# A change to a kernel

A Trainium2 kernel in Tile. Each change is traced through the code before it is run; then its result is given, and at the end why.

## The inputs

From the reference program:

~~~python
D_MODEL = 1024
BATCH = 1
SEQ = 256
DEPTH = 1
HEAD_DIM = 64
Q_BLOCK = 128
A_HEADS = 4
IDX_HEADS = 4
IDX_DIM = 32
DSA_TOPK = 256
B_HEADS = 4
N_NSA_KV = 6
CMP_BLOCK = 32
CMP_STRIDE = 16
CMP_HIDDEN = 256
SLC_BLOCK = 64
SLC_TOPN = 16
WINDOW = 512
FORCE_SCORE = 1e9
C_HEADS = 4
C_VDIM = 2 * HEAD_DIM
N_BUCKETS = 32
MAX_DISTANCE = 128
N_BIAS_HEADS = A_HEADS + B_HEADS + C_HEADS
N_EXPERTS = 32
TOP_K = 4
D_FF = D_MODEL
SWIGLU_LIMIT = 7.0
SWIGLU_ALPHA = 1.702
DN_ALPHA = (2 * DEPTH) ** 0.25
DN_BETA = (8 * DEPTH) ** -0.25
LN_EPS = 1e-5
A_W = A_HEADS * HEAD_DIM
B_W = B_HEADS * HEAD_DIM
C_W = C_HEADS * C_VDIM
IN_SIZES = (A_HEADS * HEAD_DIM, HEAD_DIM, HEAD_DIM,
            IDX_HEADS * IDX_DIM, IDX_DIM, IDX_HEADS,
            B_HEADS * HEAD_DIM, N_NSA_KV * HEAD_DIM, 3 * B_HEADS,
            C_HEADS * 2 * HEAD_DIM, C_HEADS * 2 * HEAD_DIM, C_W,
            3 * D_MODEL)
D_IN = sum(IN_SIZES)
kernel_name = "hybrid_dsa_nsa_diff_moe_deepnorm_adaln"
def setup_inputs(seed: int = 0) -> dict:
    key = jax.random.key(seed)
    ks = jax.random.split(key, 32)
    L, D = DEPTH, D_MODEL
    cmp_in = CMP_BLOCK * HEAD_DIM
    return {
        "x": _normal(ks[0], (BATCH, SEQ, D), 1.0),
        "c": _normal(ks[1], (BATCH, D), 1.0),
        "rel_bias": _normal(ks[2], (N_BUCKETS, N_BIAS_HEADS), 0.5),
        "mod_attn_w": _normal(ks[3], (L, D, 3 * D), 0.1 * D ** -0.5),
        "mod_attn_b": _normal(ks[4], (L, 3 * D), 0.02),
        "w_in": _normal(ks[5], (L, D, D_IN), D ** -0.5),
        "cmp_pos": _normal(ks[6], (L, 2, CMP_BLOCK, HEAD_DIM), 0.1),
        "cmp_w1": _normal(ks[7], (L, 2, cmp_in, CMP_HIDDEN), cmp_in ** -0.5),
        "cmp_w2": _normal(ks[8], (L, 2, CMP_HIDDEN, HEAD_DIM), CMP_HIDDEN ** -0.5),
        "diff_lambda": _normal(ks[9], (L, 4, HEAD_DIM), 0.1),
        "diff_norm_g": 1.0 + _normal(ks[10], (L, C_VDIM), 0.02),
        "w_branch_a": _normal(ks[11], (L, A_W, D), A_W ** -0.5),
        "w_branch_b": _normal(ks[12], (L, B_W, D), B_W ** -0.5),
        "w_branch_c": _normal(ks[13], (L, C_W, D), C_W ** -0.5),
        "w_out": _normal(ks[14], (L, D, D), DN_BETA * D ** -0.5),
        "ln1_g": 1.0 + _normal(ks[15], (L, D), 0.02),
        "ln1_b": _normal(ks[16], (L, D), 0.02),
        "mod_ffn_w": _normal(ks[17], (L, D, 3 * D), 0.1 * D ** -0.5),
        "mod_ffn_b": _normal(ks[18], (L, 3 * D), 0.02),
        "router_w": _normal(ks[19], (L, D, N_EXPERTS), D ** -0.5),
        "router_b": _normal(ks[20], (L, N_EXPERTS), 0.01),
        "exp_w_gu": _normal(ks[21], (L, N_EXPERTS, D, 2 * D_FF), D ** -0.5),
        "exp_b_gu": _normal(ks[22], (L, N_EXPERTS, 2 * D_FF), 0.02),
        "exp_w_down": _normal(ks[23], (L, N_EXPERTS, D_FF, D), DN_BETA * D_FF ** -0.5),
        "exp_b_down": _normal(ks[24], (L, N_EXPERTS, D), 0.02),
        "ln2_g": 1.0 + _normal(ks[25], (L, D), 0.02),
        "ln2_b": _normal(ks[26], (L, D), 0.02),
    }
def setup_inputs(seed=0):
    import zlib
    import numpy as np
    out = dict(_drawn_inputs(seed))
    spreads = {}
    factors = {'cmp_pos': 3.288,
     'diff_lambda': 5.356,
     'diff_norm_g': 6.158,
     'router_b': 4.155,
     'exp_b_gu': 8.0,
     'exp_b_down': 6.38,
     'ln2_g': 2.801,
     'ln2_b': 2.803}
    for name, (base, spread) in spreads.items():
        noise = np.random.default_rng([zlib.crc32(name.encode()), seed]).standard_normal(out[name].shape)
        drawn = base * np.exp(spread * noise) if base else spread * noise
        out[name] = __import__('jax').numpy.asarray(drawn.astype(out[name].dtype))
    for name, factor in factors.items():
        out[name] = (out[name] * factor).astype(out[name].dtype)
    return out
~~~

## The kernel

This version passes the check below. Parts that the changes do not touch are left out, as marked.

~~~python
import math
from contextlib import ExitStack
import numpy as np
import concourse.bass as bass
import concourse.tile as tile
from concourse import mybir
F32 = mybir.dt.float32
F32R = mybir.dt.float32r
I32 = mybir.dt.int32
AF = mybir.ActivationFunctionType
OP = mybir.AluOpType
AX = mybir.AxisListType
S = 256
D = 1024
NE = 32
LAM_INIT = 0.2
ALPHA = 2.0 ** 0.25
EPS = 1e-5
NEG = -1e30
# ... lines 20 to 32 stand in the diff
    p = np.arange(128)[:, None]
    j = np.arange(128)[None, :]
    parts = [
        ("ident", (p == j)),
        ("upper", (p < j)),
# ... lines 38 to 44 stand in the diff
        ("iota32", np.arange(32)[None, :] + 0 * p),
        ("key", 31 - np.arange(32)[None, :] + np.maximum(FIXED - np.arange(32)[None, :], 0) * 1e6 + 0 * p),
# ... lines 47 to 53 stand in the diff
    for early in (False, True):
        at, arrays = 0, []
        for name, a in parts:
            if (name in first) == early:
                a = np.asarray(a, np.float32)
                CONSTS[name] = (early, at, a.shape[1])
                at += a.shape[1]
                arrays.append(a)
        groups.append(np.ascontiguousarray(np.concatenate(arrays, 1)))
    return groups
def _buckets():
    v = np.arange(384)
# ... lines 66 to 70 left out
    one = np.zeros((33, 384), np.float32)
# ... lines 72 to 74 left out
class Stream:
    def __init__(self, nc, pool, ahead):
        self.nc, self.pool, self.ahead = nc, pool, ahead
        self.todo, self.highs, self.lows, self.parts, self.at = [], 0, 0, {}, {}
        self.extra, self.big, self.count, self.turn = None, None, 0, True
# ... lines 80 to 83 left out
    def slot(self, lasting=False):
# ... lines 85 to 92 left out
        for pool, tag, bufs in ((self.pool, "raw", RAW_BUFS), (self.pool, "hi", 4), (self.pool, "lo", LOW_BUFS),
                                (self.extra, "raw2", RAW_MORE)):
# ... lines 95 to 104 left out
    def add(self, key, get, n=2048, whole=()):
        self.at[key] = len(self.todo)
        self.todo.append((key, get, n, whole))
    def high(self, last):
        while self.highs <= min(last, 2 * len(self.todo) - 1):
            half = self.highs
            u, s = divmod(half, 2)
            key, get, n, whole = self.todo[u]
# ... lines 113 to 115 left out
            src = self.raw(self.cur[s] if isinstance(self.cur, tuple) else self.cur[:, s * m:(s + 1) * m])[:, :m]
# ... lines 117 to 122 left out
    def low(self, last):
        while self.lows <= min(last, self.highs - 1):
            part = self.parts[self.lows]
            src, hi, _, m = part
# ... lines 127 to 135 left out
    def use(self, key, s):
        h = 2 * self.at[key] + s
        if self.extra is None:
            self.ensure(h + self.ahead)
        src, hi, lo, m = self.parts.pop(h)
        if hi is None:
            return lambda a, w: src[:, a:a + w]
        return lambda a, w: (hi[:, a:a + w], lo[:, a:a + w])
def body(tc, A, taps=None):
    nc = tc.nc
    ctx = ExitStack()
    V, ACT, PE, POOL = nc.vector, nc.scalar, nc.tensor, nc.gpsimd
    with ctx:
        wp = ctx.enter_context(tc.tile_pool(name="w", bufs=1))
        cp = ctx.enter_context(tc.tile_pool(name="const", bufs=1))
        psp = ctx.enter_context(tc.tile_pool(name="ps", bufs=8, space=bass.MemoryType.PSUM))
        dp = ctx.enter_context(tc.tile_pool(name="dram", bufs=1, space=bass.MemoryType.DRAM))
        ctx.enter_context(tc.manual_schedule(engines={mybir.EngineType.PE, mybir.EngineType.SP, mybir.EngineType.Pool}))
        W = Stream(nc, wp, 3)
        def ps():
            return psp.tile([128, 512], F32, tag="b", name="b")
        def mm(out, x, w, start, stop, **kw):
            PE.matmul(out, x, w, start=start, stop=stop, skip_group_check=True, **kw)
        def mm3(out, w, xh, xl, start, stop):
            mm(out, w[0], xh, start, False)
            mm(out, w[1], xh, False, False)
            mm(out, w[0], xl, False, stop)
        def mm3b(out, xh, xl, w, start, stop):
# ... lines 164 to 178 stand in the diff
        def C(name, rows=128):
            early, at, n = CONSTS[name]
            return (cst1 if early else cst)[:rows, at:at + n]
# ... lines 182 to 184 left out
        pp = cp.tile([128, 2, 64], F32, name="pp")
        cnt = cp.tile([128, 32], F32, name="cnt")
        def s8(shape, name, dt=F32):
            return cp.tile(shape, dt, tag="s8", name=name, bufs=6)
        g2d = dp.tile([1, D], F32, name="g2d")
        modd = dp.tile([2, D], F32, name="modd")
        p1 = ExitStack()
        with p1:
# ... lines 193 to 298 left out
            def lam_begin():
                for e in range(2):
                    V.tensor_tensor_reduce(out=dj, in0=dl[:, e * 128:e * 128 + 64],
                                           in1=dl[:, e * 128 + 64:e * 128 + 128],
                                           scale=1.0, scalar=0.0, op0=OP.mult, op1=OP.add, accum_out=lam[:, e:e + 1])
# ... lines 304 to 553 left out
                def begin():
                    state["a"] = s4("acc")
                    nc.sync.dma_start(out=state["a"], in_=A["bias0"][bias_row])
                def half(n):
                    r = W.raw(A["modg"][r0 + n // 2][:, (n % 2) * D:(n % 2 + 1) * D])
                    V.scalar_tensor_tensor(state["a"], r, scol[:, n:n + 1],
                                           state["a"], op0=OP.mult, op1=OP.add)
# ... lines 561 to 606 left out
            class Map:
                def __init__(self, qb, base, kt, bt):
                    self.qb, self.base, self.kt, self.bt = qb, base, kt, bt
# ... lines 610 to 625 left out
                def weigh(self):
                    V.reciprocal(self.sm, self.sm)
                    self.factor()
# ... lines 629 to 637 left out
            class PairMap(Map):
                def __init__(self, qb, e, kt, bt, v, o, first, last, gate, k):
                    super().__init__(qb, 64 * e, kt, bt)
                    self.e, self.v, self.o, self.first, self.last, self.gate, self.k = e, v, o, first, last, gate, k
# ... lines 642 to 654 left out
                def finish(self):
                    if self.last:
                        o = self.o["b"]
                        ACT.activation(oh[:, self.k], o[:, 0:256], AF.Copy)
                        V.tensor_sub(ol[:, self.k], o[:, 0:256], oh[:, self.k].bitcast(F32))
            oc = []
            class First(Map):
# ... lines 662 to 665 left out
                finish = product
            class Second(Map):
                def __init__(self, other, h, *args):
                    super().__init__(*args)
                    self.other, self.h = other, h
# ... lines 671 to 682 left out
                def finish(self):
                    pass
            bias = {1: bias_tile(1), 0: bias_tile(0)}
# ... lines 686 to 718 left out
            def step_of(step):
# ... lines 720 to 722 left out
                def weigh():
                    if 0 <= step - 1 < n_maps:
                        maps[step - 1].weigh()
# ... lines 726 to 738 left out
                def out():
                    nonlocal pending
                    if pending is not None:
                        gate_out(pending)
                        pending = None
                def finish():
                    if 0 <= step - 4 < n_maps:
                        maps[step - 4].finish()
                def gate():
                    nonlocal pending
                    if halves:
                        u, s = halves.pop(0)
                        gate_half(u, s)
                        if s == 1:
                            pending = u
                def rows():
                    for _ in range(1 + (step % 3 == 0)):
                        row_task()
                weigh()
                ensure()
                out()
                gate()
                transposes()
                scores()
                rows()
                product()
                finish()
            with tc.manual_schedule(engines={mybir.EngineType.DVE, mybir.EngineType.Activation}):
# ... lines 767 to 773 stand in the diff
                    yb[dq] = [ps(), ps(), ps()]
                w = W.use(("br", dq), s)
                for g, (k0, k1) in enumerate(((0, 2), (2, 4), (4, 8))):
# ... lines 777 to 783 left out
            def rest(n):
# ... lines 785 to 867 left out
            h2 = s8([128, 2, D], "h2")
# ... lines 869 to 949 left out
            mm(b[:, 64:96], C("ones"), mask[:, 0], True, False)
            mm(b[:, 64:96], C("ones"), mask[:, 1], False, True)
            warm(4)
            V.tensor_mul(ex, ex, mask)
            V.tensor_reduce(es, ex, axis=AX.X, op=OP.add)
            V.reciprocal(es, es)
            V.tensor_tensor(pp[:, :, 32:64], ex, es[:, :, None].to_broadcast([128, 2, 32]), OP.mult)
            V.scalar_tensor_tensor(pp[:, :, 0:32], b[:, 0:64].rearrange("p (i e) -> p i e", i=2), -BIG, mask,
                                   op0=OP.add, op1=OP.mult)
            V.tensor_copy(cnt, b[:, 64:96])
        mp = ctx.enter_context(tc.tile_pool(name="moe", bufs=1, reuse_waits="tile"))
# ... lines 961 to 982 stand in the diff
        def run(table, t):
            for f in table.pop(t, []):
                f()
# ... lines 986 to 1093 stand in the diff
                w = W.use((self.key, u), s)
                if u < 8:
                    c, kh = divmod(u, 2)
                    if kh == 0 and s == 0:
                        self.b = ps()
# ... lines 1099 to 1108 stand in the diff
                    if kh == 0 and s == 0:
                        self.y[n] = ps()
                    y = self.y[n]
                    for k2 in range(2):
                        a = slice((2 * s + k2) * 128, (2 * s + k2 + 1) * 128)
                        mm(y, self.act[kh][:, a], w(k2 * 512, 512), (kh, s, k2) == (0, 0, 0), (kh, s, k2) == (1, 1, 1))
                    if kh == 1 and s == 1:
# ... lines 1116 to 1135 stand in the diff
                at(side, t, high)
                at(side, t + 1, low)
                def scatter():
                    for i in range(2):
# ... lines 1140 to 1146 stand in the diff
                    return
                w = [W.use((self.key, v), s) for s in range(2)]
                X = self.G.x(self.slot)
                if v < 8:
                    f, r = divmod(v, 4)
                    if r == 0:
                        self.b = ps()
# ... lines 1154 to 1163 stand in the diff
                    if r == 0:
                        self.y = ps()
                    for k2 in range(2):
                        c = 2 * (r % 2) + k2
                        for e in range(2):
                            mm(self.y[64 * e:64 * e + 64], self.act[r // 2][:, c * 64:c * 64 + 64], w[e](k2 * 512, 512),
                               r + k2 == 0, r + k2 == 4, tile_position=(0, 64 * e))
                    if r == 3:
                        self.leave()
            def part(self, f, b):
                t = self.t0 + 8 * f + 8
# ... lines 1175 to 1211 stand in the diff
                W.high(base + t + AHEAD)
                run(side, t)
                run(last, t)
# ... lines 1215 to 1252 stand in the diff
            kj = pq[:, 0]
            V.scalar_tensor_tensor(key, cnt, 32.0, C("key"), op0=OP.mult, op1=OP.add)
            V.scalar_tensor_tensor(kj, key, 1.0, C("id32"), op0=OP.mult, op1=OP.mult, accum_out=kcol[:, 0:1])
# ... lines 1256 to 1270 stand in the diff
            mm(b[0:1, 32:64], kcol[0:32, 0:1], perm[0:32], True, True)
            z = ps()
            for i in range(2):
# ... lines 1274 to 1280 stand in the diff
        def sort_3():
            for s in range(2):
                b = ps()
                rows = slice(32 * s, 32 * s + 32)
                for i in range(2):
                    mm(b[:, i * 32:i * 32 + 32], ppT[rows, i * 128:(i + 1) * 128], perm[rows], True, True,
                       tile_position=(32 * s, 0))
# ... lines 1288 to 1297 stand in the diff
        def sort_4():
            bdn = acc_bias[0]
            for i in range(2):
                for n in range(2):
                    mm(acc[i][n], ppT[32:64, i * 128:(i + 1) * 128], bdn[32:64, n * 512:(n + 1) * 512], False, False,
                       tile_position=(32, 0))
        acc_bias = []
        at(first, 35, load_4)
# ... lines 1306 to 1341 stand in the diff
            nc.sync.dma_start(out=r[0:8], in_=A["rows"])
            nc.sync.dma_start(out=r[8:9], in_=g2d)
        def spread_row(j, n):
            b = ps()
            mm(b, C("ident", 9)[:, j:j + 1].to_broadcast([9, 128]), spread_rows["in"][0:9, n * 512:(n + 1) * 512],
# ... lines 1347 to 1350 left out
            def out():
                for i in range(2):
                    x = xr[:, i, n * 512:(n + 1) * 512]
                    V.tensor_tensor(x, x, b, op)
# ... lines 1355 to 1360 left out
        def plan_rows(t, f, *args):
            at(turn, t, lambda: at(side, t + 2, f(*args)))
        end = 24 * len(experts)
        at(first, 60, load_rows)
        at(first, end - 30, load_rows)
        for n in range(2):
            plan_rows(64 + 4 * n, first_norm, n, 4, OP.mult)
            plan_rows(66 + 4 * n, first_norm, n, 5, OP.add)
            for m, j in enumerate((6, 7, 8)):
                plan_rows(end - 26 + 6 * n + 2 * m, keep_row, j, n)
        sweep(experts, end, 2 * W.at[0, 0])
        lng, lnb, g2 = (spread_rows[j] for j in (6, 7, 8))
# ... lines 1373 to 1385 stand in the diff
        halves = (slice(0, 512), slice(512, 1024))
        def add(i, n):
            r, c = rr[i], halves[n]
            V.tensor_mul(r[:, c], acc[i][n], g2[:, c])
            V.scalar_tensor_tensor(r[:, c], xr[:, i, c], ALPHA, r[:, c], op0=OP.mult, op1=OP.add,
                                   accum_out=st[i][:, n:n + 1])
        def spread(i):
            V.tensor_scalar(mv[i][:, 0:1], st[i][:, 0:1], st[i][:, 1:2], -1.0 / D, op0=OP.add, op1=OP.mult)
            ACT.activation(junk[i], rr[i], AF.Square, bias=mv[i][:, 0:1], accum_out=mv[i][:, 1:2])
            ACT.activation(rs[i][:, 0:1], mv[i][:, 1:2], AF.Sqrt, bias=eps[:], scale=1.0 / D)
        def finish(i, n, queue):
            r = rr[i][:, halves[n]]
            V.scalar_tensor_tensor(r, r, mv[i][:, 0:1], lng[:, halves[n]], op0=OP.add, op1=OP.mult)
            V.scalar_tensor_tensor(r, r, rs[i][:, 0:1], lnb[:, halves[n]], op0=OP.mult, op1=OP.add)
            queue.dma_start(out=A["out"][i][:, halves[n]], in_=r)
# ... lines 1401 to 1408 left out
        ACT.activation(r, r, AF.Identity, bias=rs[0][:, 1:2], scale=rs[0][:, 0:1])
# ... lines 1410 to 1439 left out
    at = np.cumsum([0, 256, 64, 64, 128, 32, 4, 256, 384, 12, 512, 512, 512, 3072])
# ... lines 1441 to 1483 left out
~~~

## The check

Each version is built for the chip and then run in the instruction-level simulator with its race detector on. The run must end, and the outputs must be finite and agree with the reference within bounds. A version can fail by a data race, a semaphore race, a deadlock, NaN or inf, wrong values, a read of memory that it has not written, or a refusal by the build. The simulator fills memory that was never written with NaN and refuses most reads of bytes that still belong to an earlier tile. Tile gives a tile its slot at its first write; tiles of one tag take their slots in the order in which the code first writes them, while other ready work may be reordered; a deadlock over slots is found when the kernel is built.

## Change 1, to the kernel above

~~~diff
--- before.py
+++ after.py
@@ -20,13 +20,13 @@
 TAKEN = -3e38
 BIG = 1000.0
 CAP = 128
-HALF = 64
 FIXED = 2
-WIDE = 8
+WIDE = 9
+NARROW = 18
 RAW_BUFS = 10
 LOW_BUFS = 4
 RAW_MORE = 11
-PAIRS = 3
+PAIRS = 4
 AHEAD = 4
 CONSTS = {}
 def _constants():
@@ -38,7 +38,6 @@
         ("ones", np.ones((128, 128))),
         ("fold16", (p % 16 == np.arange(16)[None, :])),
         ("iota", np.where(j < CAP, j - BIG, 0.0) + 0 * p),
-        ("iota64", np.arange(64)[None, :] - BIG + 0 * p),
         ("diag", np.where(j <= p, 0.0, NEG)),
         ("cmp0", np.where(16 * np.arange(32)[None, :] + 31 <= p, 0.0, NEG)),
         ("cmp1", np.where((16 * np.arange(32)[None, :] + 31 <= p + 128) & (np.arange(32)[None, :] < 15), 0.0, NEG)),
@@ -47,7 +46,6 @@
         ("swap", (j == (p + 64) % 128)),
         ("id32", (p % 32 == np.arange(32)[None, :])),
         ("row", p),
-        ("side", (p // 64 == np.arange(2)[None, :])),
     ]
     first = ("upper", "fold16", "diag", "cmp0", "cmp1", "swap")
     groups = []
@@ -164,15 +162,19 @@
             mm(out, xh, w[0], start, False)
             mm(out, xh, w[1], False, False)
             mm(out, xl, w[0], False, stop)
-        def add_units(key, half, wide):
-            def get(u):
-                if wide:
-                    return half(u, 0), half(u, 1)
-                if u < 8:
-                    f, r = divmod(u, 4)
-                    return tuple(half(4 * f + 2 * up + r // 2, r % 2) for up in range(2))
-                r = u - 8
-                return tuple(half(8 + 2 * (r // 2) + n, r % 2) for n in range(2))
+        def add_units(key, half, slots):
+            def get(v):
+                if slots == 128:
+                    return half(v, 0), half(v, 1)
+                if slots == 64:
+                    f, r = divmod(v, 4)
+                    if f < 2:
+                        return tuple(half(4 * f + 2 * up + r // 2, r % 2) for up in range(2))
+                    return tuple(half(8 + 2 * (r // 2) + n, r % 2) for n in range(2))
+                r, pair = divmod(v, 2)
+                if r < 4:
+                    return tuple(half(4 * pair + 2 * up + r // 2, r % 2) for up in range(2))
+                return tuple(half(8 + 2 * f + pair, r - 4) for f in range(2))
             for u in range(12):
                 W.add((key, u), lambda u=u: get(u), whole=(0, 1))
         cst = cp.tile([128, A["cst"].shape[1]], F32, name="cst")
@@ -767,7 +769,7 @@
                 for step in range(n_maps + 4):
                     step_of(step)
             for p in range(FIXED):
-                add_units(p, lambda u, s, p=p: A["wexp"][p, u][:, s * D:(s + 1) * D], False)
+                add_units(p, lambda u, s, p=p: A["wexp"][p, u][:, s * D:(s + 1) * D], 64)
             yb, mt = {}, {}
             def branch_half(dq, s):
                 if s == 0:
@@ -961,22 +963,17 @@
         W.extra, W.big, W.count = mp, s8, RAW_BUFS
         def t2k(name, bufs, dt=F32):
             return mp.tile([128, 512], dt, tag=name, name=name, bufs=bufs)
-        bgr = W.slot()
-        bgu = mp.tile([128, D], F32R, name="bgu")
-        for s in range(4):
-            nc.sync.dma_start(out=bgr[32 * s:32 * s + 32, :], in_=A["bgu"][s // 2])
-        def choose(sel, src, p, past, engine=POOL):
+        bgu = W.slot()
+        for e in range(2):
+            nc.sync.dma_start(out=bgu[32 * e:32 * e + 32], in_=A["bgu"][e])
+        def choose(sel, src, p, slots, past, engine=POOL):
             for i in range(2):
+                out = sel[:, i].rearrange("p (r j) -> p r j", j=slots)
+                iota = C("iota")[:, None, 0:slots].to_broadcast([128, 128 // slots, slots])
                 if past:
-                    engine.tensor_scalar(sel[:, i], C("iota"), src[:, i, p:p + 1], -float(past), op0=OP.subtract,
-                                         op1=OP.is_equal)
+                    engine.tensor_scalar(out, iota, src[:, i, p:p + 1], -float(past), op0=OP.subtract, op1=OP.is_equal)
                 else:
-                    engine.tensor_scalar(sel[:, i], C("iota"), src[:, i, p:p + 1], None, op0=OP.is_equal)
-        def choose_64(sel, src, p, engine=POOL):
-            for i in range(2):
-                engine.tensor_scalar(sel[:, i].rearrange("p (r j) -> p r j", r=2),
-                                   C("iota64")[:, None, :].to_broadcast([128, 2, 64]), src[:, i, p:p + 1], None,
-                                   op0=OP.is_equal)
+                    engine.tensor_scalar(out, iota, src[:, i, p:p + 1], None, op0=OP.is_equal)
         first, side, last, turn = {}, {}, {}, {}
         def at(table, t, f):
             table.setdefault(t, []).append(f)
@@ -986,108 +983,84 @@
         class Group:
             def __init__(self, src, members, past=0):
                 self.src, self.members, self.past = src, members, past
-                self.wide = [s for s, (p, wide) in enumerate(members) if wide]
-                self.narrow = [s for s, (p, wide) in enumerate(members) if not wide]
-                self.pickN = {}
-                self.width = 128 * len(self.wide) + 64 * len(self.narrow)
+                self.width = sum(n for p, n in members)
             def x(self, s):
-                a = 128 * s if s in self.wide else 128 * len(self.wide) + 64 * self.narrow.index(s)
-                return self.X[:, :, a:a + (128 if s in self.wide else 64)]
+                a = sum(n for p, n in self.members[:s])
+                return self.X[:, :, a:a + self.members[s][1]]
             def choose(self, engine=POOL):
                 self.X = mp.tile([128, 8, 192], F32, tag="X", name="X", bufs=2)
-                self.sel = mp.tile([128, 2, 256], F32R, tag="sel", name="sel", bufs=1)
+                self.sel = mp.tile([128, 2, 256], F32, tag="sel", name="sel", bufs=1)
                 self.selT = mp.tile([128, 2, 256], F32R, tag="selT", name="selT", bufs=1)
                 self.wsl = mp.tile([128, 2], F32, tag="wsl", name="wsl", bufs=2)
-                for s, (p, wide) in enumerate(self.members):
-                    sel = self.sel[:, :, 128 * s:128 * s + 128]
-                    if wide:
-                        choose(sel, self.src, p, self.past, engine)
-                    else:
-                        choose_64(sel, self.src, p, engine)
-            def biases(self):
-                for s in self.narrow:
-                    p = self.members[s][0]
-                    self.pickN[s] = mp.tile([128, 128], F32R, tag="pickN", name="pickN", bufs=4)
-                    POOL.tensor_copy(self.pickN[s].rearrange("p (e s) -> p e s", e=2),
-                                     pick[:, :, p:p + 1].to_broadcast([128, 2, 64]))
-            def gather(self, t, c2, s):
-                tok = (tokh, tokl)[s]
-                nw, nn = len(self.wide), len(self.narrow)
-                width = self.width
+                for s, (p, n) in enumerate(self.members):
+                    choose(self.sel[:, :, 128 * s:128 * s + 128], self.src, p, n, self.past, engine)
+            def gather(self, t, c2):
                 b = ps()
+                n = self.members[0][1]
                 for c in range(2):
                     for i in range(2):
-                        sel = self.sel[:, i, 0:width]
-                        if nn == 2:
-                            sel = self.sel[:, i].rearrange("p (s j) -> p s j", s=2)[:, :, 0:64]
-                        mm(b[:, c * width:(c + 1) * width], tok[:, i, (2 * c2 + c) * 128:(2 * c2 + c + 1) * 128],
-                           sel, i == 0, i == 1)
-                bv = b[:, 0:2 * width].rearrange("p (c w) -> p c w", c=2)
-                k = slice(2 * c2, 2 * c2 + 2)
-                def out():
-                    x = self.X[:, k, 0:width]
-                    if s == 0:
-                        ACT.activation(x, bv, AF.Copy)
-                    else:
-                        V.tensor_add(x, bv, x)
-                at(side, t + 2, out)
-            def w(self, i, p):
-                return (pqw if self.src is pq else ppw)[:, i, p]
+                        sel = self.sel[:, i, 0:self.width]
+                        if len(self.members) == 2 and n < 128:
+                            sel = self.sel[:, i].rearrange("p (s j) -> p s j", s=2)[:, :, 0:n]
+                        mm(b[:, c * self.width:(c + 1) * self.width],
+                           h2[:, i, (2 * c2 + c) * 128:(2 * c2 + c + 1) * 128], sel, i == 0, i == 1)
+                at(side, t + 2, lambda: ACT.activation(
+                    self.X[:, 2 * c2:2 * c2 + 2, 0:self.width],
+                    b[:, 0:2 * self.width].rearrange("p (c w) -> p c w", c=2), AF.Copy))
             def slots(self, t):
                 n = len(self.members)
                 b = ps()
                 for s in range(n):
                     for i in range(2):
                         PE.transpose(b[:, s * 256 + i * 128:s * 256 + i * 128 + 128],
-                                     self.sel[:, i, s * 128:s * 128 + 128].bitcast(F32), C("ident"))
+                                     self.sel[:, i, s * 128:s * 128 + 128], C("ident"))
                 at(side, t + 2, lambda: ACT.activation(
                     self.selT[:, 0:n], b[:, 0:n * 256].rearrange("p (s t) -> p s t", s=n), AF.Copy))
             def weights(self, t):
+                w = pqw if self.src is pq else ppw
                 n = len(self.members)
                 b = ps()
-                for s, (p, wide) in enumerate(self.members):
+                for s, (p, _) in enumerate(self.members):
                     for i in range(2):
-                        mm(b[:, 2 * s:2 * s + 2], self.sel[:, i, s * 128:s * 128 + 128], self.w(i, p), i == 0, i == 1)
-                at(side, t + 2, lambda: V.tensor_reduce(self.wsl[:, 0:n], b[:, 0:2 * n].rearrange("p (s r) -> p s r", s=n),
-                                                        axis=AX.X, op=OP.add))
+                        mm(b[:, s:s + 1], self.sel[:, i, s * 128:s * 128 + 128], w[:, i, p:p + 1], i == 0, i == 1)
+                at(side, t + 2, lambda: V.tensor_copy(self.wsl[:, 0:n], b[:, 0:n]))
             def now(self):
                 self.choose()
-                self.biases()
                 for c2 in range(4):
-                    for s in range(2):
-                        self.gather(-2, c2, s)
-                        run(side, 0)
+                    self.gather(-2, c2)
+                    run(side, 0)
                 self.slots(-2)
                 self.weights(-2)
                 run(side, 0)
-            def plan(self, t, gathers, rest):
-                at(side, t, self.choose)
-                at(side, t, self.biases)
-                for n, x in enumerate(gathers):
-                    at(turn, x, lambda x=x, n=n: self.gather(x, n // 2, n % 2))
-                at(turn, rest, lambda: self.slots(rest))
-                at(turn, rest + 2, lambda: self.weights(rest + 2))
+            def plan(self, t):
+                at(side, t - 4, self.choose)
+                for c2 in range(4):
+                    at(turn, t + 1 + 6 * c2, lambda c2=c2: self.gather(t + 1 + 6 * c2, c2))
+                at(turn, t + 29, lambda: self.slots(t + 29))
+                at(turn, t + 31, lambda: self.weights(t + 31))
         acc = []
         class Expert:
-            def __init__(self, G, slot, key, pick, t0):
-                self.G, self.slot, self.key, self.pick, self.t0 = G, slot, key, pick, t0
-                self.gm, self.th, self.act, self.y = {}, {}, {}, {}
-            def gate(self, f, v, width, t):
-                gm, th = self.gm[f], self.th[f] = t2k("gm", 1), t2k("th", 1)
-                def begin():
-                    V.tensor_scalar(gm[:, :width], v, 7.0, None, op0=OP.min)
-                    ACT.activation(th[:, :width], gm[:, :width], AF.Tanh, scale=0.851)
-                at(side, t, begin)
-                at(side, t + 2, lambda: V.scalar_tensor_tensor(gm[:, :width], th[:, :width], 1.0, gm[:, :width],
-                                                               op0=OP.add, op1=OP.mult))
+            def __init__(self, G, slot, key, t0):
+                self.G, self.slot, self.key, self.t0 = G, slot, key, t0
+                self.place = G.members[slot][0]
+                self.act, self.y = {}, {}
+            def clipped(self, v, z, bias, gate):
+                shape = [128, z.shape[1], z.shape[2]]
+                V.tensor_tensor(v, z, bias[:, :, None].to_broadcast(shape), OP.add)
+                if gate:
+                    V.tensor_scalar(v, v, 7.0, None, op0=OP.min)
+                else:
+                    V.tensor_scalar(v, v, 7.0, -7.0, op0=OP.min, op1=OP.max)
             def weigh(self, y):
                 wsl = self.G.wsl[:, self.slot:self.slot + 1]
                 yh, yl = t2k("yh", 2, F32R), t2k("yl", 1, F32R)
                 return (yh, yl, lambda: ACT.activation(yh, y, AF.Copy, scale=wsl),
                         lambda: V.scalar_tensor_tensor(yl, y, wsl, yh.bitcast(F32), op0=OP.mult, op1=OP.subtract))
-            def begin_acc(self):
-                if not acc:
-                    acc.extend([[ps(), ps()], [ps(), ps()]])
+            def turned(self, gu):
+                z = ps()
+                for j in range(4):
+                    PE.transpose(z[:, j * 128:(j + 1) * 128], gu[:, j * 128:(j + 1) * 128], C("ident"))
+                return z
         class Wide(Expert):
             def step(self, h):
                 u, s = divmod(h, 2)
@@ -1099,10 +1072,9 @@
                     b = self.b
                     for k2 in range(2):
                         k = 4 * kh + 2 * s + k2
-                        mm(b, self.G.x(self.slot)[:, k], w(k2 * 512, 512), k == 0, False)
+                        mm(b, self.G.x(self.slot)[:, k], w(k2 * 512, 512), k == 0, k == 7)
                     if kh == 1 and s == 1:
                         f, up = divmod(c, 2)
-                        mm(b, self.pick[:, up].to_broadcast([128, 128]), bgu[:, f * 512:(f + 1) * 512], False, True)
                         self.part(f, up, b)
                 else:
                     kh, n = divmod(u - 8, 2)
@@ -1116,20 +1088,22 @@
                         self.leave(n)
             def part(self, f, up, b):
                 t = self.t0 + 8 * f + 4 * up + 4
-                if not up:
-                    return self.gate(f, b, 512, t + 1)
-                def finish():
-                    gm, up = self.gm[f], self.th[f]
-                    V.tensor_scalar(up, b, 7.0, -7.0, op0=OP.min, op1=OP.max)
-                    V.scalar_tensor_tensor(gm, up, 1.0, gm, op0=OP.add, op1=OP.mult)
-                at(side, t, finish)
+                gu = t2k("gu", 1)
+                at(side, t, lambda: ACT.activation(gu, b, AF.Copy))
                 def turned():
-                    z = ps()
-                    for j in range(4):
-                        PE.transpose(z[:, j * 128:(j + 1) * 128], self.gm[f][:, j * 128:(j + 1) * 128], C("ident"))
-                    a = self.act[f] = t2k("an", 2)
-                    at(first, t + 2, lambda: ACT.activation(a, z, AF.Copy))
-                at(turn, t + f, turned)
+                    z = self.turned(gu).rearrange("p (c s) -> p c s", c=4)
+                    bias = biasT[:, self.place, :, f, up]
+                    def gate():
+                        self.gm, self.th = t2k("gm", 1), t2k("th", 1)
+                        self.clipped(self.gm.rearrange("p (c s) -> p c s", c=4), z, bias, True)
+                        ACT.activation(self.th, self.gm, AF.Tanh, scale=0.851)
+                    def both():
+                        a = self.act[f] = t2k("an", 2)
+                        self.clipped(a.rearrange("p (c s) -> p c s", c=4), z, bias, False)
+                        V.scalar_tensor_tensor(self.gm, a, 1.0, self.gm, op0=OP.add, op1=OP.mult)
+                        V.scalar_tensor_tensor(a, self.th, 1.0, self.gm, op0=OP.add, op1=OP.mult)
+                    at(side, t + 2, both if up else gate)
+                at(turn, t, turned)
             def leave(self, n):
                 t = self.t0 + 22 + 2 * n
                 yh, yl, high, low = self.weigh(self.y[n])
@@ -1140,7 +1114,40 @@
                         for yy in (yh, yl):
                             mm(acc[i][n], self.G.selT[:, self.slot, i * 128:(i + 1) * 128], yy, False, False)
                 at(turn, t + 1, scatter)
-        class Narrow(Expert):
+        class Split(Expert):
+            def activation(self, z, m, slots, bias, t):
+                gm, th, up = t2k("gm", 1), t2k("th", 1), t2k("up", 1)
+                a = t2k("an", 2)
+                z = z.rearrange("p (m e s) -> p m e s", m=m, e=2)
+                def v(x):
+                    return x[:, 0:256].rearrange("p (m s) -> p m s", m=m)
+                def begin():
+                    self.clipped(v(gm), z[:, :, 0], bias[0], True)
+                    ACT.activation(th[:, 0:256], gm[:, 0:256], AF.Tanh, scale=0.851)
+                    self.clipped(v(up), z[:, :, 1], bias[1], False)
+                    V.scalar_tensor_tensor(gm[:, 0:256], up[:, 0:256], 1.0, gm[:, 0:256], op0=OP.add, op1=OP.mult)
+                at(side, t, begin)
+                at(side, t, lambda: V.scalar_tensor_tensor(a[:, 0:256], th[:, 0:256], 1.0, gm[:, 0:256],
+                                                           op0=OP.add, op1=OP.mult))
+                return a
+            def leave(self):
+                t = self.t0 + 24
+                yh, yl, high, low = self.weigh(self.y)
+                at(side, t, high)
+                at(side, t + 1, low)
+                def scatter():
+                    if not acc:
+                        acc.extend([[ps(), ps()], [ps(), ps()]])
+                    for i in range(2):
+                        for yy in (yh, yl):
+                            for n in range(2):
+                                rows = slice(64 * n, 64 * n + 64)
+                                mm(acc[i][n], self.G.selT[rows, self.slot, i * 128:(i + 1) * 128],
+                                   yy[rows], first_of_all(self) and yy is yh, False, tile_position=(64 * n, 0))
+                at(turn, t + 1, scatter)
+        def first_of_all(expert):
+            return expert.key == 0
+        class Narrow(Split):
             def step(self, h):
                 v, odd = divmod(h, 2)
                 if not odd:
@@ -1154,10 +1161,9 @@
                     b = self.b
                     for k2 in range(2):
                         for e in range(2):
-                            mm(b[64 * e:64 * e + 64], X[:, 2 * r + k2], w[e](k2 * 512, 512), r + k2 == 0, False,
+                            mm(b[64 * e:64 * e + 64], X[:, 2 * r + k2], w[e](k2 * 512, 512), r + k2 == 0, r + k2 == 4,
                                tile_position=(0, 64 * e))
                     if r == 3:
-                        mm(b, self.G.pickN[self.slot], bgu[:, f * 512:(f + 1) * 512], False, True)
                         self.part(f, b)
                 else:
                     r = v - 8
@@ -1175,37 +1181,39 @@
                 gu = t2k("gu", 1)
                 at(side, t, lambda: ACT.activation(gu, b, AF.Copy))
                 def turned():
-                    z = ps()
-                    for j in range(4):
-                        PE.transpose(z[:, j * 128:(j + 1) * 128], gu[:, j * 128:(j + 1) * 128], C("ident"))
-                    zv = z.rearrange("p (c e s) -> p c e s", c=4, e=2)
-                    gm, th = t2k("gm", 1), t2k("th", 1)
-                    a = self.act[f] = t2k("an", 2)
-                    def v(x):
-                        return x[:, 0:256].rearrange("p (c s) -> p c s", c=4)
-                    def begin():
-                        V.tensor_scalar(v(gm), zv[:, :, 0], 7.0, None, op0=OP.min)
-                        ACT.activation(th[:, 0:256], gm[:, 0:256], AF.Tanh, scale=0.851)
-                        V.tensor_scalar(v(a), zv[:, :, 1], 7.0, -7.0, op0=OP.min, op1=OP.max)
-                        V.scalar_tensor_tensor(gm[:, 0:256], a[:, 0:256], 1.0, gm[:, 0:256], op0=OP.add, op1=OP.mult)
-                    at(side, t + 2, begin)
-                    at(side, t + 2, lambda: V.scalar_tensor_tensor(a[:, 0:256], th[:, 0:256], 1.0, gm[:, 0:256],
-                                                                   op0=OP.add, op1=OP.mult))
+                    self.act[f] = self.activation(self.turned(gu), 4, 64,
+                                                  [biasT[:, self.place, :, f, e] for e in range(2)], t + 2)
                 at(turn, t + 1, turned)
-            def leave(self):
-                t = self.t0 + 24
-                yh, yl, high, low = self.weigh(self.y)
-                at(side, t, high)
-                at(side, t + 1, low)
-                def scatter():
-                    self.begin_acc()
-                    for i in range(2):
-                        for yy in (yh, yl):
-                            for n in range(2):
-                                rows = slice(64 * n, 64 * n + 64)
-                                mm(acc[i][n], self.G.selT[rows, self.slot, i * 128:(i + 1) * 128],
-                                   yy[rows], self.t0 == 0 and yy is yh, False, tile_position=(64 * n, 0))
-                at(turn, t + 1, scatter)
+        class Few(Split):
+            def step(self, h):
+                r, rest = divmod(h, 4)
+                if rest != 3:
+                    return
+                w = [W.use((self.key, 2 * r + e // 2), e % 2) for e in range(4)]
+                X = self.G.x(self.slot)
+                if r in (0, 4):
+                    self.b = ps()
+                for k2 in range(2):
+                    for e in range(4):
+                        c = 2 * (r % 4) + k2
+                        x = X[:, c] if r < 4 else self.act[0][:, 64 * c + 32 * (e % 2):64 * c + 32 * (e % 2) + 32]
+                        mm(self.b[32 * e:32 * e + 32], x, w[e](k2 * 512, 512), c == 0, c == (7 if r < 4 else 3),
+                           tile_position=(0, 32 * e))
+                if r == 3:
+                    self.part(self.b)
+                elif r == 5:
+                    self.y = self.b
+                    self.leave()
+            def part(self, b):
+                t = self.t0 + 16
+                gu = t2k("gu", 1)
+                at(side, t, lambda: ACT.activation(gu, b, AF.Copy))
+                def turned():
+                    self.act[0] = self.activation(
+                        self.turned(gu), 8, 32,
+                        [biasT[:, self.place].rearrange("p c f e -> p (c f) e")[:, :, e] for e in range(2)], t + 1)
+                at(turn, t, turned)
+        KIND = {128: Wide, 64: Narrow, 32: Few}
         def sweep(experts, total, base):
             for t in range(total + 2):
                 run(first, t)
@@ -1215,38 +1223,22 @@
                 if t < total:
                     experts[t // 24].step(t % 24)
                 run(turn, t)
-        G0 = Group(pp, [(1, False), (0, False)])
+        G0 = Group(pp, [(1, 64), (0, 64)])
         G0.choose(V)
         W.high(2 * W.at[0, 0] + AHEAD)
-        ACT.activation(bgu, bgr, AF.Copy)
-        for s in (1, 3):
-            r = slice(32 * s, 32 * s + 32)
-            V.tensor_sub(bgu[r], bgr[r], bgu[r].bitcast(F32))
-        for g in range(2):
-            b = ps()
-            for c in range(4):
-                for i in range(2):
-                    mm(b[:, c * 128:(c + 1) * 128], h2[:, i, (4 * g + c) * 128:(4 * g + c + 1) * 128],
-                       G0.sel[:, i].bitcast(F32).rearrange("p (s j) -> p s j", s=2)[:, :, 0:64], i == 0, i == 1)
-            ACT.activation(G0.X[:, 4 * g:4 * g + 4, 0:128], b.rearrange("p (c w) -> p c w", c=4), AF.Copy)
-        tokh = s8([128, 2, D], "tokh", F32R)
-        tokl = s8([128, 2, D], "tokl", F32R)
+        for c2 in range(4):
+            G0.gather(-2, c2)
+            run(side, 0)
         key = mp.tile([128, 32], F32, name="key")
         kcol = mp.tile([128, 2], F32, name="kcol")
         perm = mp.tile([128, 32], F32, name="perm")
-        pick = mp.tile([128, 2, 32], F32R, name="pick")
-        pqw = mp.tile([128, 2, 32, 2], F32R, name="pqw")
-        ppw = mp.tile([128, 2, FIXED, 2], F32R, name="ppw")
-        def half_weights(w, src):
-            V.tensor_scalar(w[:, :, :, 0], src, 0.5, None, op0=OP.mult)
-            V.scalar_tensor_tensor(w[:, :, :, 1], src, 0.5, w[:, :, :, 0].bitcast(F32), op0=OP.mult, op1=OP.subtract)
+        pqw = mp.tile([128, 2, 32], F32, name="pqw")
+        ppw = mp.tile([128, 2, FIXED], F32, name="ppw")
+        biasT = mp.tile([128, 32, 4, 2, 2], F32, name="biasT")
         order = mp.tile([1, 33], I32, name="order")
-        flag = mp.tile([1, 3], F32, name="flag")
+        flag = mp.tile([1, 4], F32, name="flag")
         ppT = mp.tile([64, S], F32, name="ppT")
         pq = mp.tile([128, 2, 32], F32, name="pq")
-        for i in range(2):
-            at(last, 1 + i, lambda i=i: ACT.activation(tokh[:, i], h2[:, i], AF.Copy))
-            at(last, 2 + i, lambda i=i: V.tensor_sub(tokl[:, i], h2[:, i], tokh[:, i].bitcast(F32)))
         at(turn, 2, lambda: G0.slots(2))
         at(turn, 3, lambda: G0.weights(3))
         def sort_1():
@@ -1256,15 +1248,12 @@
             V.scalar_tensor_tensor(kj, key, kcol[:, 0:1], C("ones")[:, 0:32], op0=OP.is_gt, op1=OP.mult,
                                    accum_out=kcol[:, 1:2])
             V.tensor_scalar(perm, C("iota32"), kcol[:, 1:2], None, op0=OP.is_equal)
-            half_weights(ppw, pp[:, :, 32:32 + FIXED])
-            for e in range(2):
-                V.tensor_scalar(pick[:, e], perm, C("side")[:, e:e + 1], None, op0=OP.mult)
+            V.tensor_scalar(ppw, pp[:, :, 32:32 + FIXED], 0.5, None, op0=OP.mult)
             V.tensor_reduce(flag[:, 0:1], cnt[0:1, :], axis=AX.X, op=OP.max)
             V.tensor_scalar(flag[:, 0:1], flag[:, 0:1], float(CAP), None, op0=OP.is_gt)
             V.tensor_reduce(flag[:, 1:2], cnt[0:1, 0:FIXED], axis=AX.X, op=OP.max)
-            V.tensor_scalar(flag[:, 1:2], flag[:, 1:2], float(HALF), None, op0=OP.is_gt)
+            V.tensor_scalar(flag[:, 1:2], flag[:, 1:2], 64.0, None, op0=OP.is_gt)
             V.tensor_tensor(flag[:, 0:1], flag[:, 0:1], flag[:, 1:2], OP.max)
-            G0.biases()
         def sort_2():
             b = ps()
             mm(b[0:1, 0:32], C("row", 32), perm[0:32], True, True)
@@ -1274,7 +1263,9 @@
                 PE.transpose(z[:64, i * 128:(i + 1) * 128], pp[:, i], C("ident"))
             def out():
                 V.tensor_copy(order[:, 0:32], b[0:1, 0:32])
-                V.tensor_scalar(flag[:, 2:3], b[0:1, 32 + WIDE:33 + WIDE], 32.0 * (HALF + 1), None, op0=OP.is_ge)
+                for n, (p, slots) in enumerate(((WIDE, 64), (NARROW, 32))):
+                    V.tensor_scalar(flag[:, 2 + n:3 + n], b[0:1, 32 + p:33 + p], 32.0 * (slots + 1), None, op0=OP.is_ge)
+                V.tensor_tensor(flag[:, 0:1], flag[:, 0:1], flag[:, 3:4], OP.max)
                 V.tensor_tensor(order[:, 32:33], flag[:, 0:1], flag[:, 2:3], OP.max)
                 ACT.activation(ppT, z[:64, 0:256], AF.Copy)
             at(side, 1, out)
@@ -1288,10 +1279,21 @@
                 def out(s=s, b=b):
                     b = b[:, 0:64].rearrange("p (i e) -> p i e", i=2)
                     if s:
-                        half_weights(pqw, b)
+                        V.tensor_scalar(pqw, b, 0.5, None, op0=OP.mult)
                     else:
                         V.tensor_copy(pq, b)
                 at(side, 3, out)
+        def sort_biases():
+            b = ps()
+            for c in range(4):
+                for f in range(2):
+                    for e in range(2):
+                        k = 4 * c + 2 * f + e
+                        rows = slice(32 * e, 32 * e + 32)
+                        mm(b[:, 32 * k:32 * k + 32], bgu[rows, 512 * f + 128 * c:512 * f + 128 * c + 128], perm[rows],
+                           True, True, tile_position=(32 * e, 0))
+            at(side, 6, lambda: V.tensor_copy(biasT.rearrange("p q c f e -> p (c f e) q"),
+                                              b.rearrange("p (k q) -> p k q", k=16)))
         def load_4():
             acc_bias.append(W.slot())
             nc.sync.dma_start(out=acc_bias[0][32:64], in_=A["bdn"])
@@ -1306,36 +1308,36 @@
         at(side, 0, sort_1)
         at(turn, 0, sort_2)
         at(turn, 2, sort_3)
+        at(turn, 4, sort_biases)
         at(turn, 39, sort_4)
         def rank_of(p):
             return nc.sync.value_load(order[0:1, p:p + 1], min_val=0, max_val=NE - 1)
-        def add_place(key, p, wide):
+        def add_place(key, p, slots):
             state = {}
             def half(u, s):
                 if "r" not in state:
                     state["r"] = rank_of(p)
                 return A["wexp"][bass.ds(state["r"], 1), u][:, :, s * D:(s + 1) * D].rearrange("a p c -> p (a c)")
-            add_units(key, half, wide)
-        few, many = list(range(WIDE, NE)), list(range(FIXED, WIDE))
-        groups = [G0]
-        while few:
-            pair = [(few.pop(0), False), (few.pop(0), False)]
-            groups.append(Group(pq, pair))
-            if many:
-                groups.append(Group(pq, [(many.pop(0), True), (few.pop(0), False)]))
+            add_units(key, half, slots)
+        def slots_of(p):
+            return 64 if p < FIXED else 128 if p < WIDE else 64 if p < NARROW else 32
+        by = {n: [(p, n) for p in range(FIXED, NE) if slots_of(p) == n] for n in KIND}
+        groups = [G0, Group(pq, [by[64].pop(0), by[64].pop(0)])]
+        while by[32]:
+            groups.append(Group(pq, [by[128].pop(0), by[64].pop(0)]))
+            groups.append(Group(pq, [by[32].pop(0), by[32].pop(0)]))
+        assert not any(by.values())
         places = [(G, s) for G in groups for s in reversed(range(len(G.members)))]
-        assert len(places) == NE and not many
         experts = []
         for n, (G, s) in enumerate(places):
-            p, wide = G.members[s]
+            p, slots = G.members[s]
             if n >= FIXED:
-                add_place(p, p, wide)
-            experts.append((Wide if wide else Narrow)(G, s, p, pick[:, :, p:p + 1], 24 * n))
+                add_place(p, p, slots)
+            experts.append(KIND[slots](G, s, p, 24 * n))
         for n, (G, s) in enumerate(places):
             nxt = groups.index(G) + 1
             if nxt < len(groups) and s == 0:
-                t = 24 * n
-                groups[nxt].plan(t - 4, [t + 1 + 3 * x for x in range(8)], t + 29)
+                groups[nxt].plan(24 * n)
         spread_rows = {}
         def load_rows():
             r = spread_rows["in"] = W.slot()
@@ -1373,13 +1375,19 @@
         more = nc.values_load(order[0:1, 32:33], min_val=0, max_val=1)
         W.turn = False
         with tc.If(more > 0):
-            for p, past in ([(p, HALF + n * CAP) for p in range(FIXED) for n in range(2)]
-                            + [(p, CAP) for p in range(FIXED, WIDE)] + [(p, HALF) for p in range(WIDE, 17)]):
-                key = ("more", p, past)
-                add_place(key, p, True)
-                G = Group(pq, [(p, True)], past)
+            rest = [([(p, 128)], 64 + n * 128) for p in range(FIXED) for n in range(2)]
+            rest += [([(p, 128)], 128) for p in range(FIXED, WIDE)]
+            for a, b, n in ((WIDE, NARROW, 64), (NARROW, NE, 32)):
+                rest += [([(q, n) for q in range(p, min(p + 2, b))], n) for p in range(a, b, 2)]
+            for members, past in rest:
+                G = Group(pq, members, past)
+                todo = []
+                for s, (p, n) in enumerate(members):
+                    key = ("more", p, past)
+                    add_place(key, p, n)
+                    todo.append(KIND[n](G, s, key, 24 * s))
                 G.now()
-                sweep([Wide(G, 0, key, pick[:, :, p:p + 1], 0)], 24, 2 * W.at[key, 0])
+                sweep(todo, 24 * len(todo), 2 * W.at[todo[0].key, 0])
         W.turn = True
         rr, junk = ([W.slot(lasting=True) for _ in range(2)] for _ in range(2))
         st, mv, rs = ([mp.tile([128, 2], F32, tag=t, name=t, bufs=2) for _ in range(2)] for t in ("st", "mv", "rs"))
~~~

### Trace

1. The hunks, in order.
- Constants: `WIDE` 9, `NARROW` 18, `PAIRS` 4; `HALF`, `iota64`, `side` removed.
- `add_units`: takes `slots` (128, 64, 32); new unit order for 32.
- Fixed experts pass 64.
- `bgu` becomes one raw slot, partitions 0 to 63; `choose` takes `slots`.
- `Group`: `sel` is F32, `gather` reads `h2`, `weights` has one column per member.
- `Expert.clipped`, `Expert.turned`; `Wide` loses its bias matmul and transposes gate and up separately through tag `gu`.
- `Split`, `Few` (four column tiles of 32), tag `up`, `first_of_all`.
- G0 gather; `pqw`, `ppw` in F32; `biasT`; `flag` has 4 columns.
- `sort_biases`: 16 matmuls into one `ps()` tile.
- Groups by slot count; the overflow `If` covers all places.

2. Group counts. `by[128]` is places 2 to 8 (7), `by[64]` 9 to 17 (9), `by[32]` 18 to 31 (14). The first pair takes two of `by[64]`, leaving 7. Each loop trip takes one 128, one 64, two 32; seven trips empty all three, so `assert not any(by.values())` holds. Places: 2 + 2 + 28 = 32.

3. `choose`. With `slots` 32, `out` is [128, 4, 32] and `iota` columns 0:32 are broadcast four times; with 64, twice; with 128, once. `iota` holds j - BIG, equal to the removed `iota64` on 0:64. All 128 columns of each member are written.

4. `gather`. Widths: 128 (64+64), 192 (128+64), 64 (32+32). For 192, `sel[:, i, 0:192]` is the wide member and the first copy of the narrow one; c = 1 writes columns 192:384 of 512. For 32+32 the view `[:, :, 0:32]` gives 64 columns. Each c runs i = 0 (start) and i = 1 before the next start, so no open group loses its bits. `x(s)` offsets 0 and 128, 64 or 32 match. `X` has 192 columns, enough.

Does `h2` stay alive? It is an `s8` tile of 6 slots, now read up to the `If`, and `W.big = s8`. `tokh` and `tokl`, two long-lived tiles of that tag, are gone, so one long holder replaces two. How `slot` uses `big` is left out.

5. `plan` times. For G0's last place n = 1, t = 24: `choose` at 20, gathers at 25, 31, 37, 43, last copy at 45, before the group's first step at 48. `slots` at 53 writes `selT` (bufs 1) at side 55; the previous scatter is at turn 49. `weights` at 55 reads `sel`; the next `choose` is at 72 - 4 = 68. First use of `wsl` is at t0 + 22 or later. These orders hold.

6. `Few` units. `get(v)` with r, pair = divmod(v, 2): `w[e]` is unit 2r + e//2, half e%2, that is `half(4*(e//2) + 2*(e%2) + r//2, r%2)`, so quadrant e holds f = e//2, up = e%2. k = 2r + k2 runs 0 to 7 with kh = r//2, s = r%2, as `Wide` indexes it. After `turned`, chunk j has columns (f, up, slot), so m = 2c + f, matching the bias view `p (c f) e`. `a[:, 0:256]` is (c, f, s): column 64c + 32f, which is the slice `x` takes. Down: for r = 4, 5, `w[e]` is `half(8 + 2*(e%2) + e//2, r - 4)`, so kh = f = e%2, n = e//2, and c = 2(r%4) + k2 runs 0 to 3. Quadrants 0, 1 hold n = 0 and 2, 3 hold n = 1; `selT` rows repeat the 32 slots four times, so the scatter over `rows` of 64 adds both f parts. The arithmetic agrees. The four outputs are column tiles on disjoint quadrants, and the start at c = 0 clears only its own quadrant. `act[0]` is set at turn 16 and written at side 17, before h = 19.

7. `Wide.part`. f = 0: gate t = t0 + 4, `gu` copied at side 4, transposed at turn 4, `gate` at side 6; up at 8, `both` at 10. f = 1: 12 and 16, `both` at 18. The first down step is h = 16, u = 8, kh = 0, reading `act[0]` from side 10; kh = 1 begins at h = 20. `gm = (up+1)*gm`, `a = (th+1)*gm`, with the 0.5 in `pqw`: the same product as before. `clipped` reads one PSUM input and one SBUF input, which is legal on VectorE.

8. First read of `biasT`. Written at side 6. Expert 0's `part(0)` has t = 8, `turned` at turn 9, `begin` at side 10. The write comes first. `perm` is written by `sort_1` at side 0 on all 128 partitions, so rows 0:64 exist. `bgu` rows 0:32 and 32:64 come from the two DMAs.

9. `sort_biases`, run by hand. One tile: `b = ps()`, [128, 512] fp32, one bank. k = 0: e = 0, rows 0:32, `tile_position=(0, 0)`, output `b[:, 0:32]`. k = 1: e = 1, rows 32:64, `tile_position=(32, 0)`, output `b[:, 32:64]`. k = 8: e = 0, columns 256:288. k = 15: e = 1, columns 480:512. Every output spans 128 partitions, so all four quadrants of the same bank, 32 fp32 columns each, and the row tile alternates with every matmul.

Does anything order k = 0 and k = 1? They are neighbours on TensorE, on disjoint bytes, with no data dependency and no other engine's instruction between. The Trainium skill ("TensorE: Matmul & The Clock Gate") states that matmuls start and end in program order, but that those in different row groups run concurrently, starting about 4 ns apart. So queue order does not separate the writes. The Trainium skill ("PSUM — Partial Sum Buffer") states that different row tiles may not access one bank at the same time, that software must synchronise them, and that such writes into one bank and quadrant raised the collision error at 4 or more fp32 columns. Tile gives two TensorE instructions queue order only. `skip_group_check=True` adds no wait.

Two other row-tiled places avoid this: `sort_3` takes `b = ps()` inside `for s`, one bank per row tile, and the scatter in `leave` of `Split` sends row tile 64n to `acc[i][n]`, a separate tile per n. `sort_biases` puts both row tiles in one bank: an unordered pair of PSUM writes, fifteen times over.

10. Remaining places. `flag` columns 2 and 3 are written before the two `max` reads. `first_of_all` is true for key 0, at t0 = 24, while place 1 (reversed order, s = 0 holds expert 1) needs checking: `places` starts with s = 1, member (0, 64), so key 0 is at t0 = 0 and scatters first. Keys in the `If` are tuples, never equal to 0. `sort_biases` holds its bank from turn 4 to side 6, before `acc` takes four banks at turn 25. SBUF: `bgu` in `mp` (4 KiB), `pickN`, `pick` leave; `biasT` and `up` (2 KiB each) arrive, so no growth.

11. Weighing. Indices, biases and write-before-read orders close. The bank conflict of step 9 is present on every schedule, at turn 4 of the first sweep, ahead of all `Few` code and the `If`. A slot deadlock or a refusal at build would come earlier, but no printed line shows one. The forecast is a data race in the form of a PSUM bank conflict between row tiles in `sort_biases`.

Verdict before the run: it fails with a data race (chance of passing: 14 in 100).

### Result

The version failed with a data race.

~~~text
PsumBankConflict: PSUM bank conflict (core 0): PE WRITE(b_3344) and the earlier PE WRITE(b_3344) both use PSUM bank 6, partitions 0-31, and nothing orders them: the earlier instruction is PE instruction #1735 and engine PE is only synchronized with PE instructions through #1714. PSUM collision: two Tensor Engine matmuls from different row tiles (stationary operands at SBUF partitions 0 and 32, tiling mode 32x128) write the same PSUM bank quadrant (partitions 0-127 and 0-127) without ordering. The PE array runs different row tiles of one tiling mode concurrently; on trn2 this is NRT error 1004 (PSUM_COLLISION) at 4 or more fp32 columns per matmul and silently wrong sums at 1-2 columns.
Prior Instruction I-3345 :  PE Matmult wait:S[DMAHW3_49]>=320 out=[dt.float32@b_3344_set:[[512, 128], [1, 32]]] in=[dt.float32@perm_3286_set:[[32, 32], [1, 32]], dt.float32@raw_3249_set:[[1024, 32], [1, 128]]] start_tensor_calc=True stop_tensor_calc=True tile_size=(32, 128) tile_position=(0, 0) 
Current Instruction I-3346 :  PE Matmult wait:S[DMAHW4_49]>=320 out=[dt.float32@b_3344_set+32:[[512, 128], [1, 32]]] in=[dt.float32@perm_3286_set+1024:[[32, 32], [1, 32]], dt.float32@raw_3249_set+32768:[[1024, 32], [1, 128]]] start_tensor_calc=True stop_tensor_calc=True tile_size=(32, 128) tile_position=(32, 0) 
~~~

## Trying a fix

Step 9 found this: I-3345 and I-3346 are k = 0 and k = 1 of `sort_biases`, row tiles 0 and 32, both writing `b_3344` in bank 6 unordered. The repair must give each row tile its own `ps()` tile, as `sort_3` does; no other printed place repeats the slip.

~~~diff
--- before.py
+++ after.py
@@ -1285,14 +1285,13 @@
                 at(side, 3, out)
         def sort_biases():
-            b = ps()
-            for c in range(4):
-                for f in range(2):
-                    for e in range(2):
-                        k = 4 * c + 2 * f + e
-                        rows = slice(32 * e, 32 * e + 32)
-                        mm(b[:, 32 * k:32 * k + 32], bgu[rows, 512 * f + 128 * c:512 * f + 128 * c + 128], perm[rows],
-                           True, True, tile_position=(32 * e, 0))
-            at(side, 6, lambda: V.tensor_copy(biasT.rearrange("p q c f e -> p (c f e) q"),
-                                              b.rearrange("p (k q) -> p k q", k=16)))
+            for e in range(2):
+                b = ps()
+                rows = slice(32 * e, 32 * e + 32)
+                for k in range(8):
+                    c, f = divmod(k, 2)
+                    mm(b[:, 32 * k:32 * k + 32], bgu[rows, 512 * f + 128 * c:512 * f + 128 * c + 128], perm[rows],
+                       True, True, tile_position=(32 * e, 0))
+                at(side, 6, lambda e=e, b=b: V.tensor_copy(biasT.rearrange("p q c f e -> p (c f) e q")[:, :, e],
+                                                           b[:, 0:256].rearrange("p (k q) -> p k q", k=8)))
         def load_4():
             acc_bias.append(W.slot())
~~~

Each row tile now writes 256 columns of its own bank, and two live tiles never share one. The two copies at side 6 fill e = 0 and e = 1 of `biasT` before the first read at side 10. The cost is one more PSUM tile from turn 4 to side 6, while only the expert's `b` and the `weights` tile are live among the printed ones: four of eight. A later value fault in the new kinds could still be hidden, but their indices close. Chance of passing: 83 in 100.

The patched version passed the check.

The pass bears out the cause, and the patch cures the fault: the two row tiles no longer share a bank, and all sixteen products remain. It gives up the alternation of row tiles between neighbouring matmuls, holds one more PSUM tile, and makes two copies where one stood. A wait between the two row tiles would also have satisfied the rule, so "must" in the forecast is too strict. The forecast's tile count covers printed lines only, and the pass does not test it. The patched version was not run on a chip.

## Why change 1 failed

The rule is in the Trainium skill, "PSUM — Partial Sum Buffer": different row tiles may not write one bank at once, and software must separate them. Before the change the biases came from matmuls over all 128 rows of `bgu`, into the expert's own `b`, so no row tiles were involved.

A chip would meet the fault too: at 32 fp32 columns, above the page's 4, the collision error 1004 is to be expected (not run on a chip).

The trace in hindsight. Step 9 decided it, with the right pair. Step 10 is false in "true for key 0, at t0 = 24": key 0 has t0 = 0, as the same step then states. Step 4 left the life of `h2` resting on the left-out `slot`, and `G.now` reads `h2` inside the `If` as well; "adds no wait" in step 9 was a guess about the builder, which the message bears out. The run reached the simulator, so the build found no slot deadlock or refusal. The trace named no second fault, and none showed. The patched version alters only `sort_biases`; whether the `If` body executed is not shown.

To carry over. Where a change adds matmuls whose `tile_position` row differs, list the PSUM tile each one writes: two row tiles of one tiling mode must not write the same bank and quadrant without a wait or an explicit drain between them, even on disjoint columns. One `ps()` tile per row tile separates them.
